# A change to a kernel

A Trainium2 kernel in Tile. Each change is traced through the code before it is run; then its result is given, and at the end why.

## The inputs

From the reference program:

~~~python
D_MODEL = 1024
BATCH = 1
SEQ = 256
DEPTH = 2
D_MIX = D_MODEL
HEAD_DIM = 64
DIFF_HEADS = D_MIX // 256
DIFF_QK_DIM = HEAD_DIM
DIFF_V_DIM = 2 * HEAD_DIM
DSA_HEADS = D_MIX // 256
DSA_DIM = HEAD_DIM
IDX_HEADS = D_MIX // 128
IDX_DIM = HEAD_DIM
FOX_HEADS = D_MIX // 256
FOX_DIM = HEAD_DIM
DIFF_WIDTH = DIFF_HEADS * DIFF_V_DIM
DSA_WIDTH = DSA_HEADS * DSA_DIM
FOX_WIDTH = FOX_HEADS * FOX_DIM
DSA_TOPK_MAX = 256
Q_BLOCK = 128
ROPE_THETA = 10000.0
LN_EPS = 1e-5
SUBLN_EPS = 1e-5
NEG_INF = -1e30
DEEPNORM_ALPHA = (2 * DEPTH) ** 0.25
DEEPNORM_BETA = (8 * DEPTH) ** -0.25
IDX_WEIGHT_SCALE = (IDX_HEADS * IDX_DIM) ** -0.5
VALUE_COLS = ('diff_v', 'dsa_v', 'fox_v')
IN_WIDTH = sum(n for _, n in IN_SPLITS)
CTX_LEN = 256
GRID_W = 64
EPS = 1e-6
D_CONV = 512
CONV_WIDTH = 31
GLA_HEADS = 4
GLA_DK = 64
GLA_DV = 128
GLA_QK = GLA_HEADS * GLA_DK
GLA_V = GLA_HEADS * GLA_DV
GLA_RANK = 16
GLA_GATE_NORM = 16.0
GLA_CHUNK = 64
ATT_HEADS = 8
ATT_KV_HEADS = 2
ATT_HD = 64
def setup_inputs(seed=0):
    out = dict(first_inputs(seed))
    for name, value in second_inputs(seed + 1).items():
        if name != "x":
            out[name + "_2"] = value
    return out
def setup_inputs(seed=0):
    import zlib
    import numpy as np
    out = dict(_drawn_inputs(seed))
    spreads = {}
    factors = {'b_f': 64.0,
     'lam_q1': 4.398,
     'lam_k1': 4.757,
     'lam_q2': 5.287,
     'g_subln': 8.0,
     'norm_g_2': 8.0,
     'b_mod_2': 6.679,
     'b_in_2': 8.0,
     'conv_dw_b_2': 8.0,
     'conv_ln_g_2': 8.0,
     'conv_ln_b_2': 8.0,
     'gla_b_gate_2': 8.0,
     'gla_norm_g_2': 8.0,
     'q_norm_g_2': 8.0,
     'k_norm_g_2': 8.0}
    for name, (base, spread) in spreads.items():
        noise = np.random.default_rng([zlib.crc32(name.encode()), seed]).standard_normal(out[name].shape)
        drawn = base * np.exp(spread * noise) if base else spread * noise
        out[name] = jnp.asarray(drawn.astype(out[name].dtype))
    for name, factor in factors.items():
        out[name] = (out[name] * factor).astype(out[name].dtype)
    return out
~~~

## The kernel

This version passes the check below. Parts that the changes do not touch are left out, as marked.

~~~python
import math
from contextlib import ExitStack
import numpy as np
import concourse.bass as bass
import concourse.tile as tile
from concourse import mybir
from concourse._compat import with_exitstack
F32 = mybir.dt.float32
F32R = mybir.dt.float32r
BF = mybir.dt.bfloat16
I32 = mybir.dt.int32
AF = mybir.ActivationFunctionType
OP = mybir.AluOpType
AX = mybir.AxisListType
PSUM = bass.MemoryType.PSUM
D = 1024
S = 256
KB = 8
NEG = -1e30
LOW = -3e38
ALPHA = 4 ** 0.25
KN = (5, 3, 4, 5, 2, 12, 6, 5, 4)
LOOK = (4, 2)
STEPS = ('A B ix0 E ix1 C ff ds0 ds1 D lam df0 df1 F G fo0 fo1 H h0 h1 I i0 i1', 'A B m1 ix0 E m2 ix1 C m3 ff ds0 ds1 D m4 lam df0 df1 F G m5 fo0 fo1 H h0 h1 I i0 i1')
_A = 'dsa_q dsa_k idx_k dsa_v idx_w fox_f'.split()
SPL1 = dict(diff_q=(0, 512), diff_k=(512, 512), diff_v=(1024, 512), dsa_q=(1536, 256), dsa_k=(1792, 64),
            dsa_v=(1856, 64), idx_q=(1920, 512), idx_k=(2432, 64), idx_w=(2496, 8), fox_q=(2504, 256),
            fox_k=(2760, 256), fox_v=(3016, 256), fox_f=(3272, 4), gate=(3276, 1024))
def units1():
    c = lambda *ns: [SPL1[n] for n in ns]
    u = {}
    for key, cols in (('A', c(*_A)), ('B', c('idx_q')), ('C', c('diff_q')), ('D', c('diff_k')), ('E', c('diff_v')),
                      ('H', [(3276, 512)]), ('I', [(3788, 512)])):
        u[key] = [(f'{key}{j}', 2 * j, 2, cols) for j in range(4)]
    u['F'] = [(f'F{2 * i + m}', 0, 8, [(SPL1[n][0] + 128 * m, 128)])
              for i, n in enumerate(('fox_q', 'fox_k')) for m in range(2)]
    u['G'] = [(f'G{j}', 4 * j, 4, c('fox_v')) for j in range(2)]
    return [e for st in STEPS[0].split() if st in u for e in u[st]]
def units1o():
    return [(f'O{c}{j}', 2 * j, 2, [(512 * c, 512)]) for c in range(2) for j in range(4)]
def ncols(cols):
    return sum(n for _, n in cols)
def pack(w, units):
    parts = []
    for _, k0, kk, cols in units:
        blk = w.reshape(-1, 128, w.shape[1])[k0:k0 + kk]
        blk = np.concatenate([blk[:, :, a:a + n] for a, n in cols], axis=2)
        parts.append(np.ascontiguousarray(blk.transpose(1, 0, 2)).reshape(-1))
    return np.concatenate(parts)
def unit_table(prefix, units, base):
    t = []
    for key, _, kk, cols in units:
# ... lines 53 to 56 left out
def bc(ap, shape):
    return ap.to_broadcast(shape)
class Ctx:
    pass
class WStream:
    def __init__(self, g, table, ahead_dma, ahead_split, f32):
        self.g, self.table = g, table
        self.idx = {t[0]: i for i, t in enumerate(table)}
# ... lines 65 to 69 left out
    def _dma(self):
# ... lines 71 to 74 left out
        t = g.sp.tile([128, kk * n], F32, name=f'wr_{key}', tag='wraw', bufs=g.RAW)
# ... lines 76 to 79 left out
    def _split(self):
# ... lines 81 to 85 left out
        wh = g.sp.tile([128, kk * n], F32R, name=f'wh_{key}', tag='wh', bufs=g.WB)
        wl = g.sp.tile([128, kk * n], F32R, name=f'wl_{key}', tag='wl', bufs=g.WB)
        g.nc.scalar.copy(wh, r)
# ... lines 89 to 117 left out
    for _ in range(3):
# ... lines 119 to 125 left out
def split_out(g, hi, lo, src, scale=1.0, scalar_ap=None):
    nc = g.nc
    sc = scalar_ap if scalar_ap is not None else scale
    nc.scalar.activation(hi, src, AF.Copy if scalar_ap is None else AF.Identity, scale=sc)
    return nc.vector.scalar_tensor_tensor(lo, src, sc, hi.bitcast(F32), op0=OP.mult, op1=OP.subtract)
def softmax_rows(g, ps, nh, K, scale, name):
    nc = g.nc
    mx = g.sp.tile([128, nh], F32, name=name + 'mx', tag='mx', bufs=6)
    nc.vector.tensor_reduce(mx, ps, axis=AX.X, op=OP.max)
    nb = g.sp.tile([128, nh], F32, name=name + 'nb', tag='nb', bufs=6)
    nc.vector.tensor_scalar(nb, mx, -scale, None, op0=OP.mult)
    return nb
def block1(g, l, xTh, xTl, xtok, W, last, extra=lambda c: None, pre_out=lambda: None, hold=None, each=lambda tb: None):
    nc, sp, pp = g.nc, g.sp, g.pp
    li = 0.8 - 0.6 * math.exp(-0.3 * l)
    P = lambda n: g.par(f'{n}{l}')
    idf, idb, msk = g.idf, g.idb, g.causal
    tbs = [slice(0, 128), slice(128, 256)]
    def gemm(key, n, post, nch=4, seq=False, fill=None):
        ps = [pp.tile([128, 512], F32, name=f'g{l}{key}{tb}', tag='gm', bufs=g.GM) for tb in range(2)]
        def part(tb, js):
            for j in js:
                wh, wl = W.get(f'{l}{key}{j}')
                nk = wh.shape[1]
# ... lines 150 to 156 left out
        for tb in range(2):
# ... lines 158 to 170 left out
        ps = pp.tile([128, 4, 128], F32, name=name + 'tp', tag='at', bufs=g.AT)
# ... lines 172 to 196 left out
        pt = pp.tile([128, 4, 128], F32, name=f'at{l}{tb}', tag='at', bufs=g.AT)
# ... lines 198 to 206 left out
    def idx_scores(tb):
        K = 128 * (tb + 1)
# ... lines 209 to 212 left out
        for hs in [range(p + o, p + o + 2 * hpb, 2) for o in range(0, 8, 2 * hpb) for p in range(2)]:
            ps = pp.tile([128, hpb, K], F32, name=f'is{l}{tb}{hs[0]}', tag='at', bufs=g.AT)
# ... lines 215 to 243 left out
    def attend(tb, nh, score, v_of, width, name, out):
        K = 128 * (tb + 1)
        nk = tb + 1
        sums = sp.tile([128, nh], F32, name=name + 'su', tag='su', bufs=4)
        po = pp.tile([128, nh, width], F32, name=name + 'po', tag='at', bufs=g.AT)
        for hs in (range(0, nh, 2), range(1, nh, 2)):
            n, h0 = len(hs), hs[0]
            ps = pp.tile([128, n, K], F32, name=f'{name}s{h0}', tag='at', bufs=g.AT)
            for j, h in enumerate(hs):
                score(ps[:, j, :], h, K)
            nb = softmax_rows(g, ps, n, K, 0.125, f'{name}{h0}')
            e = g.te([128, n, K], f'{name}e{h0}')
            for j, h in enumerate(hs):
                nc.scalar.activation(e[:, j, :], ps[:, j, :], AF.Exp, bias=nb[:, j:j + 1], scale=0.125,
                                     accum_out=sums[:, h:h + 1])
            pT = pp.tile([128, n, nk, 128], F32, name=f'{name}t{h0}', tag='at', bufs=g.AT)
# ... lines 260 to 262 left out
            eT = g.te([128, n, nk, 128], f'{name}T{h0}')
# ... lines 264 to 269 left out
        nc.tensor.matmul(ps, idb, msk, start=False, stop=True)
    def dsa(tb, sel):
# ... lines 272 to 275 left out
        def out(po, sums):
            rc = sp.tile([128, 4], F32, name=f'drc{l}{tb}', tag='rc', bufs=4)
# ... lines 278 to 286 left out
    def scalars():
# ... lines 288 to 293 left out
        le = sp.tile([128, 2], F32, name=f'le{l}', tag='le', bufs=1)
# ... lines 295 to 301 left out
    def diff(tb, nlam):
        K, nk = 128 * (tb + 1), tb + 1
        po = pp.tile([128, 4, 128], F32, name=f'dfo{l}{tb}', tag='at', bufs=g.AT)
        sums = sp.tile([128, 4, 2], F32, name=f'dfs{l}{tb}', tag='dfs', bufs=2)
        rcs = sp.tile([128, 4, 2], F32, name=f'dfr{l}{tb}', tag='dfr', bufs=2)
        hpg = 512 // K
        for h0 in range(0, 4, hpg):
            es, nbs = [], []
            for m in range(2):
                r = slice(64 * m, 64 * m + 64)
                ps = pp.tile([128, hpg, K], F32, name=f'df{l}{tb}{h0}{m}', tag='at', bufs=g.AT)
# ... lines 313 to 317 left out
                nb = softmax_rows(g, ps, hpg, K, 0.125, f'df{l}{tb}{h0}{m}')
                e = g.te([128, hpg, K], f'dfe{l}{tb}{h0}{m}')
                for j in range(hpg):
                    nc.scalar.activation(e[:, j, :], ps[:, j, :], AF.Exp, bias=nb[:, j:j + 1], scale=0.125,
                                         accum_out=sums[:, h0 + j, m:m + 1])
# ... lines 323 to 325 left out
            pT = pp.tile([128, hpg, nk, 128], F32, name=f'dft{l}{tb}{h0}', tag='at', bufs=g.AT)
# ... lines 327 to 333 left out
            eT = g.te([128, hpg, nk, 128], f'dfT{l}{tb}{h0}')
# ... lines 335 to 369 left out
        ps = pp.tile([4, 256], F32, name=f'fc{l}', tag='at', bufs=g.AT)
# ... lines 371 to 374 left out
    def fox(tb):
# ... lines 376 to 381 left out
        def out(po, sums):
            rc = sp.tile([128, 4], F32, name=f'frc{l}{tb}', tag='rc', bufs=4)
# ... lines 384 to 394 left out
            ps = pp.tile([128, 512], F32, name=f'gF{l}{i}', tag='gm', bufs=g.GM)
# ... lines 396 to 400 left out
        nc.scalar.activation(tg, ps, AF.Tanh, scale=0.5)
# ... lines 402 to 405 left out
        pt = pp.tile([128, 4, 128], F32, name=f'mt{l}{c}{tb}', tag='at', bufs=g.AT)
# ... lines 407 to 422 left out
        I=lambda: gemm('I', 512, lambda ps, tb: silu(1, ps, tb)),
# ... lines 424 to 433 left out
    for st in STEPS[l].split():
# ... lines 435 to 452 left out
    def norm(tb):
        y = mixed[:, tb, :]
        nm = sp.tile([128, 1], F32, name=f'nm{l}{tb}', tag='nm', bufs=2)
# ... lines 456 to 458 left out
        nc.scalar.activation(sq, y, AF.Square, bias=nm, accum_out=ss)
        r = rsqrt(g, ss, 1, 1.0 / 1024, 1e-5, f'ln{l}{tb}')
        for c in range(2):
            cs = slice(512 * c, 512 * c + 512)
            nc.vector.tensor_scalar(y[:, cs], y[:, cs], nm, r, op0=OP.add, op1=OP.mult)
            pt = pp.tile([128, 4, 128], F32, name=f'yt{l}{tb}{c}', tag='at', bufs=g.AT)
# ... lines 465 to 467 left out
            if last:
                for i in range(4):
                    k = 4 * c + i
                    nc.scalar.activation(nxT[:, k, tbs[tb]], pt[:, i, :], AF.Identity, scale=lg[:, k:k + 1],
                                         bias=lb[:, k:k + 1])
# ... lines 473 to 489 left out
    def out_add(ps, c, tb):
        cs = slice(512 * c, 512 * c + 512)
        nc.vector.scalar_tensor_tensor(mixed[:, tb, cs], xtok[:, tb, cs], ALPHA, ps, op0=OP.mult, op1=OP.add,
                                       accum_out=s2[tb][:, c:c + 1])
    pss = [pp.tile([128, 512], F32, name=f'go{l}{tb}0', tag='gm', bufs=g.GM) for tb in range(2)]
    for j in range(4):
        for tb in range(2):
            out_mm(pss[tb], 0, [j], tb)
    for tb in range(2):
        out_add(pss[tb], 0, tb)
    for tb in range(2):
        ps = pp.tile([128, 512], F32, name=f'go{l}{tb}1', tag='gm', bufs=g.GM)
# ... lines 502 to 504 left out
    for tb in range(2):
# ... lines 506 to 521 left out
def units_in2():
# ... lines 523 to 528 left out
    akv = [O2['ak'], (O2['lf'][0], 32), O2['av']]
# ... lines 530 to 551 left out
TAPS = (3, 5)
TAPG = 5
def mod_unit(g, l, W, c, whole=False):
    nc, sp, pp = g.nc, g.sp, g.pp
    n = 2 if whole else 4
    ps = pp.tile([n, 512], F32, name=f'mod{l}{c}', tag='gm', bufs=g.GM)
# ... lines 558 to 571 left out
    pt = pp.tile([128, 4, 2], F32, name=f'modt{l}{c}', tag='at', bufs=g.AT)
    for i in range(4):
        nc.tensor.matmul(pt[:, i, :], r[:, 128 * i:128 * i + 128], g.idf[0:2, 0:2] if whole else g.sel4, start=True, stop=True)
    nc.vector.tensor_add(g.mod[l][:, 4 * c:4 * c + 4, :], pt,
                         g.bmod[l][:, 4 * c:4 * c + 4, None].to_broadcast([128, 4, 2]))
    if c in (2, 3):
        k = slice(4 * (c - 2), 4 * (c - 2) + 4)
        nc.vector.scalar_tensor_tensor(g.modA[l][:, k], g.mod[l][:, 4 * c:4 * c + 4, :], 1.0,
                                       g.ng[l][:, k, None].to_broadcast([128, 4, 2]), op0=OP.add, op1=OP.mult)
def norm_prep(g, l, seqs, hT, a, n):
    nc, sp, pp = g.nc, g.sp, g.pp
    nm = f'np{l}{seqs[0][1]}{a}'
    nb, ns = n // 128, len(seqs)
    ss = pp.tile([128, ns * nb], F32, name=nm + 'ss', tag='at', bufs=g.AT)
    nk = 512 // n
    for j, (sT, w) in enumerate(seqs):
        pr = g.t2([128, 2, 256], f'{nm}pr{j}')
        for i in range(8 // nk):
            q = g.t2([128, nk, n], f'{nm}q{j}{i}')
            nc.scalar.activation(q, sT[:, nk * i:nk * i + nk, a:a + n], AF.Square)
# ... lines 592 to 597 left out
            if nk == 4:
                nc.vector.tensor_add(q[:, 2], q[:, 2], q[:, 3])
                nc.vector.tensor_add(p, p, q[:, 2])
        for b in range(nb):
            c = nb * j + b
            for i in range(2):
                nc.tensor.matmul(ss[:, c:c + 1], pr[:, i, 128 * b:128 * b + 128], g.ones[:, 0:1], start=i == 0, stop=i == 1)
    y = rsqrt(g, ss, ns * nb, 1.0 / 1024, 1e-6, nm)
    rb = pp.tile([128, ns * n], F32, name=nm + 'rb', tag='at', bufs=g.AT)
    for c in range(ns * nb):
        nc.tensor.matmul(rb[:, 128 * c:128 * c + 128], y[:, c:c + 1].to_broadcast([128, 128]), g.idf, start=True, stop=True)
    for j, (sT, w) in enumerate(seqs):
        ts = slice(256 * w + a, 256 * w + a + n)
        for k in range(0, 8, nk):
            x = g.t2([128, nk, n], f'{nm}x{j}{k}')
            for i in range(nk):
                sh = g.mod[l][:, k + i, w:w + 1]
                hh, hl = (t[(k + i) // 4][:, (k + i) % 4, ts] for t in hT)
                nc.vector.scalar_tensor_tensor(x[:, i], sT[:, k + i, a:a + n], g.modA[l][:, k + i, w:w + 1],
                                               rb[:, n * j:n * j + n], op0=OP.mult, op1=OP.mult)
                nc.scalar.activation(hh, x[:, i], AF.Identity, bias=sh)
                nc.vector.scalar_tensor_tensor(hl, x[:, i], sh, hh.bitcast(F32), op0=OP.add, op1=OP.subtract)
def new_hT(g, l):
    return [[g.k8([128, 4, 512], f'hT{s}{i}_{l}', F32R) for i in range(2)] for s in 'hl']
def block2(g, l, hT, res_of, W, out=None, fill=lambda i: None):
    nc, sp, pp = g.nc, g.sp, g.pp
    full = l == 0
    T0, NT = (0, 512) if full else (256, 256)
    TB = range(4) if full else range(2, 4)
    tks = slice(T0, 512)
    idf = g.idf
    b_all, hb = g.bin[l], g.hbin[l]
    blk = lambda n, i: slice(BLK[n] + i, BLK[n] + i + 1)
    t2 = lambda nm, w=512, dt=F32: g.t2([128, w], f'{nm}_{l}', dt)
    k8 = lambda nm, sh, dt=F32: g.k8(sh, f'{nm}_{l}', dt)
    tgt = lambda nm: sp.tile([128, NT], F32, name=f'{nm}_{l}', tag='tg', bufs=4)
    hTh, hTl = hT
    def fm(key, ts=tks):
        wh, wl = W.get(f'{l}{key}')
        n = ts.stop - ts.start
        ps = pp.tile([128, 512], F32, name=f'f{l}{key}', tag='gm', bufs=g.GM)
        for k in range(8):
            mm3(nc, ps[:, :n], wh[:, k], wl[:, k], hTh[k // 4][:, k % 4, ts], hTl[k // 4][:, k % 4, ts], k == 0, k == 7)
        return ps[:, :n]
    def tm(key, nch, tbs, n, post, seq=False):
        ps = {tb: pp.tile([128, 512], F32, name=f't{l}{key}{tb}', tag='gm', bufs=g.GM) for tb in tbs}
        def part(tb, js):
            c = slice(128 * tb, 128 * tb + 128)
            for j in js:
                wh, wl = W.get(f'{l}{key}{j}')
                for kk in range(wh.shape[1]):
# ... lines 649 to 651 left out
        h = 0 if seq else nch // 2
        for j in range(h):
            for tb in tbs:
                part(tb, [j])
        for tb in tbs:
            part(tb, range(h, nch))
            post(ps[tb][:, :n], tb)
    def row(nm, n, parts=128):
        t = sp.tile([parts, n], F32, name=f'{nm}_{l}', tag='row', bufs=g.ROW)
# ... lines 661 to 672 stand in the diff
        nc.scalar.activation(sq, src, AF.Square)
        nc.vector.tensor_reduce(ss, sq.rearrange("p (h d) -> p h d", d=64), axis=AX.X, op=OP.add)
    def rope2(x, nh, tb, which, nm):
        cos, sin = g.rope2[l][:, which, 0, tb], g.rope2[l][:, which, 1, tb]
        t = t2(nm + 'rt', 64 * nh)
        v5 = lambda a: a.rearrange("p (h a f d) -> p h a f d", a=2, f=2, d=16)
        s4 = sin.rearrange("p (a f d) -> p a f d", a=2, f=2)
        for f in range(2):
            nc.vector.tensor_mul(v5(t)[:, :, :, f, :], v5(x)[:, :, :, 1 - f, :],
                                 s4[:, None, :, f, :].to_broadcast([128, nh, 2, 16]))
        x3 = x.rearrange("p (h d) -> p h d", d=64)
        nc.vector.tensor_mul(x3, x3, cos[:, None, :].to_broadcast([128, nh, 64]))
        nc.vector.tensor_add(x, x, t)
    def gain(x, nh, which):
        x3 = x.rearrange("p (h d) -> p h d", d=64)
        nc.vector.tensor_mul(x3, x3, g.qkg[l][:, which, None, :].to_broadcast([128, nh, 64]))
    kss = sp.tile([128, 8], F32, name=f'kss{l}', tag='kss', bufs=1)
    kbs = []
# ... lines 691 to 697 stand in the diff
        nc.scalar.copy(lrT[0:32, 128 * tb:128 * tb + 128], pt)
        qk_sq(kb, 2, kss[:, 2 * tb:2 * tb + 2], f'k{tb}')
        ksl = kss[:, 2 * tb:2 * tb + 2]
        ky = rsqrt(g, ksl, 2, 1.0 / 64, 1e-6, f'kn{l}{tb}')
        k3 = kb.rearrange("p (h d) -> p h d", d=64)
        nc.vector.tensor_mul(k3, k3, ky[:, :, None].to_broadcast([128, 2, 64]))
        if tb < 2:
            gain(kb, 2, 1)
        else:
            rope2(kb, 2, tb - 2, 1, f'k{tb}')
        kd = t2(f'kd{tb}', 256)
        nc.vector.tensor_copy(kd.rearrange("p (a b d) -> p a b d", a=2, b=2), k3[:, :, None, :].to_broadcast([128, 2, 2, 64]))
# ... lines 710 to 716 stand in the diff
        qsl = rs[:, tb, :]
        qk_sq(qb, 8, qsl, f'q{tb}')
        y = rsqrt(g, qsl, 8, 1.0 / 64, 1e-6, f'qn{l}{tb}')
        nc.vector.tensor_scalar(qsl, y, 0.125, None, op0=OP.mult)
        if tb < 2:
# ... lines 722 to 732 stand in the diff
    tm('AKV', 3, (2, 3), 288, post_k, seq=full)
    if full:
        tm('AQ', 4, (0, 1), 512, post_q)
    tm('AQ', 4, (2, 3), 512, post_q, seq=full)
    NS = NT // 256
    upad, ucv = [], []
    for i in range(4):
        pv = fm(f'Va{i}')
        pg = fm(f'Vb{i}')
        up = sp.tile([128, NS, 286], F32, name=f'up{l}{i}', tag='up', bufs=g.UP)
# ... lines 743 to 746 left out
        nc.scalar.activation(tg, pg, AF.Tanh, scale=0.5, bias=hb[:, blk('glu', i)])
# ... lines 748 to 752 left out
    def conv_taps():
        for i in range(4):
            ucv.append(sp.tile([128, NT], F32, name=f'ucv{l}{i}', tag='up', bufs=g.UP))
            o = ucv[i].rearrange("p (s t) -> p s t", t=256)
            for j in range(31):
                src = upad[i][:, :, j:j + 256]
                if j == 0:
                    yield nc.vector.tensor_scalar(o, src, dw[:, i, 0:1], g.dwb[l][:, i:i + 1], op0=OP.mult, op1=OP.add)
                else:
                    yield nc.vector.scalar_tensor_tensor(o, src, dw[:, i, j:j + 1], o, op0=OP.mult, op1=OP.add)
    taps = conv_taps()
    def some_taps(n, anchor):
        for _ in range(n):
# ... lines 766 to 814 stand in the diff
        nc.scalar.activation(qkT[:, 2 + mb, :], ps, AF.Identity, bias=b_all[:, blk('gk', mb)])
    for mb in range(2):
        ps = fm(f'GQ{mb}')
        nc.scalar.activation(qkT[:, mb, tks], ps, AF.Identity, scale=0.125, bias=g.bq8[l][:, mb:mb + 1])
    gv = k8('gv', [128, 4, 512])
    for t in ((0, 1), (2, 3)):
        tm('GV', 4, t, 512, lambda ps, tb: nc.vector.tensor_add(gv[:, tb, :], ps, gvb), seq=t[0] == 0)
    st2 = g.t2([128, 2, 2, 128], f'sts{l}')
    sts = [st2[:, d] for d in range(2)]
    def gla(part):
        need_o = full or part == 1
        tsl = slice(256 * part, 256 * part + 256)
        gw = k8(f'gw{part}', [128, 2048]) if part else gw0
        of = gw[:, 0:1024].rearrange("p (t h e) -> p t h e", t=2, h=4)
        la = [t2(f'la{part}{tb}') for tb in range(2)]
        me = [t2(f'me{part}{tb}') for tb in range(2)]
        for tb in range(2):
            z = pp.tile([128, 512], F32, name=f'z{l}{part}{tb}', tag='at', bufs=g.AT)
            c = 256 * part + 128 * tb
            nc.tensor.matmul(z, lrT[:, c:c + 128], wup, start=True, stop=True)
            nc.vector.tensor_scalar(la[tb], z, 0.0, None, op0=OP.min)
            nc.vector.scalar_tensor_tensor(me[tb], la[tb], 2.0, z, op0=OP.mult, op1=OP.subtract)
            ex = nc.scalar.activation(me[tb], me[tb], AF.Exp)
        for tb in range(2):
            ln = nc.scalar.activation(me[tb], me[tb], AF.Ln, bias=1.0)
            g.after(ln, ex)
            nc.vector.tensor_sub(la[tb], la[tb], me[tb])
        for d in range(2):
            nm = f'gl{l}{part}{d}'
            cum = pp.tile([128, 2, 256], F32, name=nm + 'cum', tag='at', bufs=g.AT)
            for pr in range(2):
                for tb in range(2):
                    c0 = 256 * d + 128 * pr
                    nc.tensor.matmul(cum[:, pr, 128 * tb:128 * tb + 128], la[tb][:, c0:c0 + 128], g.gmask[:, d, :],
# ... lines 849 to 853 left out
            nc.scalar.activation(dec, last, AF.Exp, scale=1.0 / 16)
            r3 = lambda t: t.rearrange("p (r t) -> p r t", r=2)
            ks = t2(nm + 'ks')
            nc.vector.tensor_sub(ks.rearrange("p (r c t) -> p r c t", r=2, c=4),
                                 last[:, :, :, None].to_broadcast([128, 2, 4, 64]), cum4)
            nc.scalar.activation(ks, ks, AF.Exp, scale=1.0 / 16)
            nc.vector.tensor_mul(r3(ks), r3(ks), qkT[:, 2:4, tsl])
            if need_o:
                qi, ki = r3(t2(nm + 'qi')), r3(t2(nm + 'ki'))
                nc.scalar.activation(qi, cum, AF.Exp, scale=1.0 / 16)
                nc.scalar.activation(ki, cum, AF.Exp, scale=-1.0 / 16)
                nc.vector.tensor_mul(qi, qi, qkT[:, 0:2, tsl])
                nc.vector.tensor_mul(ki, ki, qkT[:, 2:4, tsl])
            pt = pp.tile([128, 2, 2, 128], F32, name=nm + 'ktp', tag='at', bufs=g.AT)
            for tb in range(2):
                for pr in range(2):
                    nc.tensor.transpose(pt[:, tb, pr, :], r3(ks)[:, pr, 128 * tb:128 * tb + 128], idf)
            kt = t2(nm + 'kt').rearrange("p (a b c) -> p a b c", a=2, b=2)
            nc.scalar.copy(kt, pt)
            pc = [pp.tile([128, 2, 2, 128], F32, name=f'{nm}c{par}', tag='at', bufs=g.AT) for par in range(2)]
            for par in range(2):
                r = slice(64 * par, 64 * par + 64)
                for tb in range(2):
                    for h in range(4):
                        pr, hf = divmod(h, 2)
                        nc.tensor.matmul(pc[par][64 * hf:64 * hf + 64, tb, pr, :], kt[r, tb, pr, 64 * hf:64 * hf + 64],
                                         gv[r, 2 * part + tb, 128 * h:128 * h + 128], start=True, stop=True)
            order = [3, 2, 1, 0] if d else [0, 1, 2, 3]
            S = gw[:, 1024:1792].rearrange("p (i r e) -> p i r e", i=3, r=2)
            before = [sts[d] if part else None] + [S[:, i] for i in range(3)]
            for i, c in enumerate(order):
                if part and i == 3:
# ... lines 886 to 897 left out
            for hf in range(2):
                pa = pp.tile([128, 4, 128], F32, name=f'{nm}a{hf}', tag='at', bufs=g.AT)
                r = slice(64 * hf, 64 * hf + 64)
                for tb in range(2):
                    c = slice(128 * tb, 128 * tb + 128)
# ... lines 903 to 907 left out
            for hf in range(2):
                po = pp.tile([128, 2, 2, 128], F32, name=f'{nm}o{hf}', tag='at', bufs=g.AT)
# ... lines 910 to 928 left out
        nm = f'gn{l}{part}'
# ... lines 930 to 934 left out
        for tb in range(2):
            nc.vector.tensor_mul(of[:, tb], of[:, tb], y[:, 4 * tb:4 * tb + 4, None].to_broadcast([128, 4, 128]))
            pt = pp.tile([128, 4, 128], F32, name=f'{nm}t{tb}', tag='at', bufs=g.AT)
# ... lines 938 to 958 left out
    def branch(bi, n, o, yh, yl, ntaps):
        for i in range(4):
            for mb in range(2):
                f = 2 * i + mb
                pm = fm(f'{n}_{f}')
# ... lines 964 to 970 left out
            for mb in range(2):
                f = 2 * i + mb
                a = acc[f // 4][:, f % 4, :]
                py = pp.tile([128, 512], F32, name=f'y{o}{l}{f}', tag='gm', bufs=g.GM)
                for k in range(4):
                    c = slice(128 * mb, 128 * mb + 128)
                    mm3(nc, py[:, :NT], wh[:, k, c], wl[:, k, c], yh[:, k, :], yl[:, k, :], k == 0, k == 3)
                if bi == 0:
                    last = nc.vector.scalar_tensor_tensor(a, sg[mb], 1.0, py[:, :NT], op0=OP.add, op1=OP.mult)
                else:
                    nc.vector.scalar_tensor_tensor(sg[mb], sg[mb], 1.0, py[:, :NT], op0=OP.add, op1=OP.mult)
                    last = nc.vector.tensor_add(a, a, sg[mb])
                some_taps(ntaps, last)
    def conv_finish():
        for _ in taps:
            pass
        ns = []
        for tb in range(NT // 128):
            pt = pp.tile([128, 4, 128], F32, name=f'cvt{l}{tb}', tag='at', bufs=g.AT)
            for f in range(4):
                nc.tensor.transpose(pt[:, f, :], ucv[f][:, 128 * tb:128 * tb + 128], idf)
            st = sp.tile([128, 6], F32, name=f'cvs{l}{tb}', tag='cvs', bufs=4)
            nc.vector.bn_stats(st, pt.rearrange("p f t -> p (f t)"))
            mv = sp.tile([128, 2], F32, name=f'cvm{l}{tb}', tag='cvm', bufs=4)
            nc.vector.bn_aggr(mv, st)
            y = rsqrt(g, mv[:, 1:2], 1, 1.0, 1e-6, f'cv{l}{tb}')
            n = t2(f'cvn{tb}')
            nc.vector.tensor_scalar(n, pt.rearrange("p f t -> p (f t)"), mv[:, 0:1], y, op0=OP.subtract, op1=OP.mult)
            ns.append(n)
        for f in range(4):
            pt = pp.tile([128, NT], F32, name=f'cvb{l}{f}', tag='at', bufs=g.AT)
            for tb in range(NT // 128):
                nc.tensor.transpose(pt[:, 128 * tb:128 * tb + 128], ns[tb][:, 128 * f:128 * f + 128], idf)
            tz = t2(f'cvz{f}', NT)
            nc.scalar.activation(tz, pt, AF.Tanh, scale=g.hclg[l][:, f:f + 1], bias=g.hclb[l][:, f:f + 1])
# ... lines 1006 to 1008 left out
    q = k8('qag', [128, 4, NT])
    gw0 = k8('gw0', [128, 2048])
    yh, yl = yk8('ag')
    acc = [k8(f'acc{i}', [128, 4, NT]) for i in range(2)]
    gate_split('ag', lambda f: aoT[:, f, :], 1.0, q, yh, yl)
    branch(0, 'm3', 'oa', yh, yl, TAPG)
    with g.tc.high_priority(g.tc.cur_priority - p0):
        goT = k8('goT', [128, 4, NT])
        gla(0)
        gla(1)
    q = k8('qgg', [128, 4, NT])
# ... lines 1020 to 1026 left out
    mh = [k8(f'mgh{i}', [128, 4, NT], F32R) for i in range(2)]
    ml = [k8(f'mgl{i}', [128, 4, NT], F32R) for i in range(2)]
# ... lines 1029 to 1032 left out
    for f in range(8):
        wh, wl = W.get(f'{l}o{f}')
        ps = pp.tile([128, 512], F32, name=f'po{l}{f}', tag='gm', bufs=g.GM)
        for k in range(8):
            mm3(nc, ps[:, :NT], wh[:, k], wl[:, k], mh[k // 4][:, k % 4, :], ml[k // 4][:, k % 4, :], k == 0, k == 7)
        nc.vector.scalar_tensor_tensor(xT[:, f, :], ps[:, NT - 256:NT], g.mod[l][:, 16 + f, 1:2], xT[:, f, :],
# ... lines 1039 to 1045 left out
def rope_tab1():
    inv = np.float32(10000.0) ** (-np.arange(0, 64, 2, dtype=np.float32) / np.float32(64))
    ang = np.arange(256, dtype=np.float32)[:, None] * inv[None, :].astype(np.float32)
    c, s = np.cos(ang).astype(np.float32), np.sin(ang).astype(np.float32)
    t = np.stack([np.concatenate([c, c], 1), np.concatenate([-s, s], 1)], axis=1)
    return t.reshape(2, 128, 2, 64).transpose(1, 0, 2, 3).reshape(128, 256)
def rope_tab2():
    t = np.arange(256)
    fr = np.float32(10000.0) ** (-np.arange(16, dtype=np.float32) / np.float32(16))
    ar = (t // 64).astype(np.float32)[:, None] * fr
    ac = (t % 64).astype(np.float32)[:, None] * fr
    c = np.concatenate([np.cos(ar), np.cos(ar), np.cos(ac), np.cos(ac)], 1)
# ... lines 1058 to 1064 stand in the diff
    hs = np.zeros((128, 4, 128), np.float32)
    for h in range(4):
# ... lines 1067 to 1073 stand in the diff
def fm(v):
    return v.reshape(-1, 128).T
def rows(v):
    return np.broadcast_to(v.reshape(1, -1), (128, v.size))
PAR1 = [(f'{n}{l}', w) for l in range(2) for n, w in (('bf', 4), ('gs', 1), ('lng', 8), ('lnb', 8), ('lam', 256))]
PAR2 = [(f'{n}{l}', w) for l in range(2) for n, w in
        (('ng', 8), ('bmod', 24), ('bin', NBLK), ('dw', 124), ('dwb', 4), ('clg', 4), ('clb', 4), ('ggn', 1),
         ('qkg', 128))] + [('cc', 16)]
def par1(inp):
    out = []
    for l in range(2):
        out += [rows(inp['b_f'][l]), fm(inp['g_subln'][l]), fm(inp['ln_g'][l]), fm(inp['ln_b'][l]),
                rows(np.concatenate([inp[n][l] for n in ('lam_q1', 'lam_k1', 'lam_q2', 'lam_k2')]))]
    return np.ascontiguousarray(np.concatenate(out, axis=1))
def par2(inp):
    out = []
    for l in range(2):
        b = inp['b_in_2'][l]
        bb = np.concatenate([b[O2[n][0]:O2[n][0] + O2[n][1]] for n in BLK])
        dw = inp['conv_dw_w_2'][l].T.reshape(4, 128, 31).transpose(1, 0, 2).reshape(128, 124)
        out += [fm(inp['norm_g_2'][l]), fm(inp['b_mod_2'][l]), fm(bb), dw, fm(inp['conv_dw_b_2'][l]),
                fm(inp['conv_ln_g_2'][l]), fm(inp['conv_ln_b_2'][l]), fm(inp['gla_norm_g_2'][l]),
                rows(np.concatenate([inp['q_norm_g_2'][l], inp['k_norm_g_2'][l]]))]
    out.append(np.stack([fm(inp['c_ctx_2']), fm(inp['c_2'][0])], axis=2).reshape(128, 16))
    return np.ascontiguousarray(np.concatenate(out, axis=1))
def rowpar(inp):
# ... lines 1100 to 1104 left out
    return np.ascontiguousarray(np.concatenate(out))
def wup(inp):
    w = np.zeros((2, 33, 512), np.float32)
# ... lines 1108 to 1111 left out
def xT_layout(x):
    return np.ascontiguousarray(x.T.reshape(8, 128, 256).transpose(1, 0, 2)).reshape(128, 2048)
def host_arrays(inp):
    h = dict(xt=xT_layout(inp['x'][0]), xtok=inp['x'][0], ctxt=xT_layout(inp['ctx_2'][0]), cst=consts(CST),
             par1=par1(inp), par2=par2(inp), rowp=rowpar(inp), wup=wup(inp))
    for i, lst in enumerate(CST1):
# ... lines 1118 to 1130 left out
    for nm, w in lst:
        v[nm] = tile_[:, o:o + w]
        o += w
    return v
def width(lst):
    return sum(w for _, w in lst)
def setup(ctx, tc, ins):
    g = type('G', (), {})()
    nc = g.nc = tc.nc
    g.tc = tc
    cp = g.cp = ctx.enter_context(tc.tile_pool(name="cst", bufs=1))
    g.pp = ctx.enter_context(tc.tile_pool(name="psum", bufs=4, space=PSUM))
    sp = g.sp = ctx.enter_context(tc.tile_pool(name="act", bufs=1))
    g.GM, g.AT, g.RAW, g.WB, g.ROW, g.K8, g.T2, g.UP, g.TE = KN
    g.k8 = lambda shape, name, dt=F32: sp.tile(shape, dt, name=name, tag='k8', bufs=g.K8)
    g.te = lambda shape, name, dt=F32: sp.tile(shape, dt, name=name, tag='te', bufs=g.TE)
    g.t2 = lambda shape, name, dt=F32: sp.tile(shape, dt, name=name, tag='t2', bufs=g.T2)
    g.dram = ctx.enter_context(tc.tile_pool(name="dram", bufs=1, space=bass.MemoryType.DRAM))
    nosync = mybir.DependencyInfo(mybir.DependencyClass.NoSync, mybir.DependencyReason.DATA)
    g.after = lambda a, b: tc.add_manual_dep(a.ins, b.ins.name, nosync, reason="one engine, this order")
# ... lines 1151 to 1157 stand in the diff
    return g
def setup1(g, ins, W):
    nc = g.nc
    v = {}
    def load(nm, lst, more=0):
        c = g.sp.tile([128, width(lst) + more], F32, name=nm, tag='up', bufs=g.UP)
        nc.sync.dma_start(c[:, 0:width(lst)], ins[nm])
        v.update(views(c, lst))
        return c
# ... lines 1167 to 1169 left out
    nc.vector.tensor_copy(g.idb, g.idf)
    g.causal = c[:, width(CST1[0]):].bitcast(BF)
    def more():
        load('cst11', CST1[1])
        g.tri, g.cmul, g.clow = v['tri'], v['cmul'], v['clow']
# ... lines 1175 to 1182 left out
    g.lnrow = ins['rowp'][0:2048][None, :].to_broadcast([128, 2048])
def setup_mod(g, ins, W):
    nc, cp = g.nc, g.cp
    pt = cp.tile([128, width(PAR2)], F32, name="par2")
# ... lines 1187 to 1197 left out
    nc.scalar.activation(t, v['cc'], AF.Tanh, scale=0.5)
# ... lines 1199 to 1204 left out
def setup2(g, ins):
# ... lines 1206 to 1211 left out
    g.hbin, g.bq8, g.hclg, g.hclb, g.ggn, g.rope2 = [], [], [], [], [], []
    for l in L:
        def scaled(src, s, nm):
            t = cp.tile([128, src.shape[1]], F32, name=f'{nm}{l}')
# ... lines 1216 to 1222 left out
        g.rope2.append(None)
    g.rowsrc = {}
    rp = ins['rowp']
    for i, (n, o, w) in enumerate((('gvb', 0, 512), ('aqb', 512, 512), ('akvb', 1024, 288))):
        g.rowsrc[n] = lambda l, o=o, w=w: rp[2048 + 1312 * l + o:2048 + 1312 * l + o + w][None, :].to_broadcast([128, w])
    g.rowsrc['wup'] = lambda l: ins['wup'][l]
def rope2_tables(g, l):
    nc = g.nc
    r = g.t2([128, 2, 2, 2, 64], f'rope2_{l}')
    g.rope2[l] = r
# ... lines 1233 to 1235 left out
        for tb in range(2):
# ... lines 1237 to 1239 left out
def load_x(g, ins, W):
    nc = g.nc
    x32 = g.k8([128, 8, 256], 'x0T')
    xTh = g.k8([128, 8, 256], 'xTh0', F32R)
    xTl = g.k8([128, 8, 256], 'xTl0', F32R)
# ... lines 1245 to 1256 left out
def table(src, prefix, units):
    t, _ = unit_table(prefix, units, 0)
# ... lines 1259 to 1261 left out
    for w, nm, kk in (('wc', 'oc', 4), ('wg', 'og', 4), ('wa', 'oa', 4), ('wo', 'o', 8)):
# ... lines 1263 to 1268 left out
def program(ctx, tc, ins, out, parts=(1, 2)):
# ... lines 1270 to 1288 left out
    for l in range(2):
        t2 = tables2(ins, l)
        o = [t2[f'{l}{k}'] for k in ORDER2]
        tab += o[:3] + m1[0] + o[3:-8] + m1[1] + o[-8:] + m1[2] if l == 0 else o
    W = WStream(g, tab, LOOK[0], LOOK[1], f32)
# ... lines 1294 to 1299 left out
    def loaded(src, nm, key=None):
# ... lines 1301 to 1317 left out
    if 1 in parts:
        xTh, xTl = load_x(g, ins, W)
        setup1(g, ins, W)
        st = block1(g, 0, xTh, xTl, lambda: load_xtok(g, ins, W), W, False)
# ... lines 1322 to 1344 left out
def kernel(**inputs):
# ... lines 1346 to 1350 left out
    ins = {k[3:-5]: nc.dram_tensor(k, a.shape, mybir.dt.from_np(a.dtype), kind="ExternalInput").ap()
# ... lines 1352 to 1358 left out
~~~

## The check

Each version is built for the chip and then run in the instruction-level simulator with its race detector on. The run must end, and the outputs must be finite and agree with the reference within bounds. A version can fail by a data race, a semaphore race, a deadlock, NaN or inf, wrong values, a read of memory that it has not written, or a refusal by the build. The simulator fills memory that was never written with NaN and refuses most reads of bytes that still belong to an earlier tile. Tile gives a tile its slot at its first write; tiles of one tag take their slots in the order in which the code first writes them, while other ready work may be reordered; a deadlock over slots is found when the kernel is built.

## Change 1, to the kernel above

~~~diff
--- before.py
+++ after.py
@@ -661,12 +661,13 @@
         g.after(nc.sync.dma_start(t, g.rowsrc[nm](l)), W.last)
         return t
     akvb, aqb, wup, gvb = row('akvb', 288), row('aqb', 512), row('wup', 512, 33), row('gvb', 512)
-    akv = k8('akv', [128, 2048])
-    avt = akv[:, 0:512].rearrange("p (t d) -> p t d", t=4)
-    akT = akv[:, 512:1536].rearrange("p (a t) -> p a t", a=2)
+    av2 = k8('av2', [128, 4, 2, 128])
+    nc.gpsimd.memset(av2[:, :, :, 64:128], 2.0)
+    k12 = k8('k12', [128, 2, 2, 512], F32R)
+    nc.vector.tensor_copy(k12[64:72, 1], g.ones[64:72, 0:1, None].to_broadcast([8, 2, 512]))
     lrT = sp.tile([33, 512], F32, name=f'lrT{l}', tag='lrT', bufs=1)
     nc.gpsimd.memset(lrT[32:33, :], 1.0)
-    aqT = k8('aqT', [128, 4, NT])
+    qtok = k8('qtok', [128, NT // 128, 512])
     rs = sp.tile([128, 4, 8], F32, name=f'rs{l}', tag='rs', bufs=1)
     def qk_sq(src, nh, ss, nm):
         sq = t2(nm + 'sq', 64 * nh)
@@ -691,7 +692,8 @@
     def post_k(ps, tb):
         kl = t2(f'kb{tb}', 160)
         nc.vector.tensor_add(kl, ps[:, 0:160], akvb[:, 0:160])
-        nc.vector.tensor_add(avt[:, tb, :], ps[:, 160:288], akvb[:, 160:288])
+        nc.vector.tensor_add(av2[:, tb, :, 0:64], ps[:, 160:288].rearrange("p (a d) -> p a d", a=2),
+                             akvb[:, 160:288].rearrange("p (a d) -> p a d", a=2))
         kb = kl[:, 0:128]
         pt = pp.tile([32, 128], F32, name=f'lrt{l}{tb}', tag='at', bufs=g.AT)
         nc.tensor.transpose(pt, kl[:, 128:160], idf)
@@ -710,7 +712,10 @@
         pt = pp.tile([128, 2, 128], F32, name=f'akt{l}{tb}', tag='at', bufs=g.AT)
         for i in range(2):
             nc.tensor.transpose(pt[:, i, :], kd[:, 128 * i:128 * i + 128], idf)
-        nc.scalar.copy(akT[:, :, 128 * tb:128 * tb + 128], pt)
+        ts = slice(128 * tb, 128 * tb + 128)
+        nc.scalar.copy(k12[:, 0, :, ts], pt)
+        nc.scalar.copy(k12[0:64, 1, :, ts], pt[0:64])
+        nc.vector.tensor_sub(k12[64:128, 0, :, ts], pt[64:128], k12[64:128, 0, :, ts].bitcast(F32))
     def post_q(ps, tb):
         qb = t2(f'qb{tb}')
         nc.vector.tensor_add(qb, ps, aqb)
@@ -722,11 +727,8 @@
             gain(qb, 8, 0)
         else:
             rope2(qb, 8, tb - 2, 0, f'q{tb}')
-        pt = pp.tile([128, 4, 128], F32, name=f'aqt{l}{tb}', tag='at', bufs=g.AT)
-        for i in range(4):
-            nc.tensor.transpose(pt[:, i, :], qb[:, 128 * i:128 * i + 128], idf)
-        c = 128 * tb - T0
-        nc.scalar.copy(aqT[:, :, c:c + 128], pt)
+        nc.vector.tensor_mul(qtok[:, tb - TB[0]].rearrange("p (h d) -> p h d", d=64), qb.rearrange("p (h d) -> p h d", d=64),
+                             qsl[:, :, None].to_broadcast([128, 8, 64]))
     aoT = k8('aoT', [128, 4, NT])
     tm('AKV', 3, (0, 1), 288, post_k)
     fill(0)
@@ -766,49 +768,68 @@
             t = next(taps, None)
             if t is not None:
                 g.after(t, anchor)
-    def attend2(tb):
-        part = tb // 2
-        K = 256 if part == 0 else 512
-        nk = K // 128
-        groups = [(0, 2), (1, 3), (4, 6), (5, 7)] if part == 0 else [(h,) for h in range(8)]
-        nm = f'at{l}{tb}'
+    def scores(tb, kv):
+        nm = f'at{l}{tb}{kv}'
+        K = 256 if tb < 2 else 512
+        q = qtok[:, tb - TB[0]].rearrange("p (h d) -> p h d", d=64)
+        qd = g.te([128, 4, 2, 64], nm + 'qd')
+        nc.scalar.copy(qd, q[:, 4 * kv:4 * kv + 4, None, :].to_broadcast([128, 4, 2, 64]))
+        pq = pp.tile([128, 4, 128], F32, name=nm + 'q', tag='at', bufs=g.AT)
+        for h in range(4):
+            nc.tensor.transpose(pq[:, h, :], qd[:, h].rearrange("p a d -> p (a d)"), idf)
+        q1 = g.te([128, 4, 128], nm + 'q1', F32R)
+        q2 = g.te([128, 4, 128], nm + 'q2', F32R)
+        nc.scalar.copy(q1, pq)
+        nc.vector.tensor_sub(q2[0:64], pq[0:64], q1[0:64].bitcast(F32))
+        mx = sp.tile([128, 4], F32, name=nm + 'mx', tag='mx', bufs=6)
+        yield q1, q2
+        n = 512 // K
+        for h in range(0, 4, n):
+            ps = pp.tile([128, n, K], F32, name=f'{nm}s{h}', tag='at', bufs=g.AT)
+            for j in range(n):
+                nc.tensor.matmul(ps[:, j, :], q1[:, h + j, :], k12[:, 0, kv, 0:K], start=True, stop=False)
+                nc.tensor.matmul(ps[:, j, :], q2[0:64, h + j, :], k12[0:64, 1, kv, 0:K], start=False, stop=True)
+            some_taps(TAPS[l], nc.vector.tensor_reduce(mx[:, h:h + n], ps, axis=AX.X, op=OP.max))
+            if h + n < 4:
+                yield
+        ms = sp.tile([128, 2, 4], F32R, name=nm + 'ms', tag='nb', bufs=6)
+        nc.vector.tensor_scalar(ms[:, 0], mx, -1.0, None, op0=OP.mult)
+        nc.vector.scalar_tensor_tensor(ms[:, 1], mx, -1.0, ms[:, 0].bitcast(F32), op0=OP.mult, op1=OP.subtract)
+        pm = pp.tile([8, 128], F32, name=nm + 'mt', tag='at', bufs=g.AT)
+        nc.tensor.transpose(pm, ms.bitcast(F32).rearrange("p a h -> p (a h)"), idf)
+        nc.vector.tensor_mul(q2[64:72], pm[:, None, :].to_broadcast([8, 4, 128]),
+                             g.hm[0:8, :, None].to_broadcast([8, 4, 128]))
+        yield
+    def weigh(tb, kv, q1, q2):
+        nm = f'at{l}{tb}{kv}'
+        nk = 2 if tb < 2 else 4
+        po = pp.tile([128, 4, 128], F32, name=nm + 'po', tag='gm', bufs=g.GM)
+        for b in range(nk):
+            bs = slice(128 * b, 128 * b + 128)
+            pe = pp.tile([128, 4, 128], F32, name=f'{nm}e{b}', tag='at', bufs=g.AT)
+            nc.tensor.matmul(pe, k12[:, 0, kv, bs], q1, start=True, stop=False)
+            nc.tensor.matmul(pe, k12[0:72, 1, kv, bs], q2[0:72], start=False, stop=True)
+            e = g.te([128, 4, 128], f'{nm}x{b}')
+            nc.scalar.activation(e, pe, AF.Exp)
+            nc.tensor.matmul(po, av2[:, b, kv, :], e, start=b == 0, stop=b == nk - 1)
+            if b < nk - 1:
+                yield
+        rc = t2(nm + 'rc').rearrange("p (h t) -> p h t", t=128)
+        nc.vector.reciprocal(rc[0:64], po[64:128])
         c = 128 * tb - T0
-        sums = sp.tile([128, 8], F32, name=nm + 'su', tag='asu', bufs=2)
-        po = pp.tile([128, 8, 64], F32, name=nm + 'po', tag='at', bufs=g.AT)
-        for hs in groups:
-            n, h0 = len(hs), hs[0]
-            ps = pp.tile([128, n, K], F32, name=f'{nm}s{h0}', tag='at', bufs=g.AT)
-            for j, h in enumerate(hs):
-                r = slice(64 * (h % 2), 64 * (h % 2) + 64)
-                nc.tensor.matmul(ps[:, j, :], aqT[r, h // 2, c:c + 128], akT[r, h // 4, 0:K], start=True, stop=True)
-            mx = sp.tile([128, n], F32, name=f'{nm}mx{h0}', tag='mx', bufs=6)
-            some_taps(TAPS[l], nc.vector.tensor_reduce(mx, ps, axis=AX.X, op=OP.max))
-            nb = sp.tile([128, n], F32, name=f'{nm}nb{h0}', tag='nb', bufs=6)
-            rsl = rs[:, tb, h0:h0 + 2 * n - 1:2]
-            nc.vector.scalar_tensor_tensor(nb, mx, -1.0, rsl, op0=OP.mult, op1=OP.mult)
-            e = g.te([128, n, K], f'{nm}e{h0}')
-            for j, h in enumerate(hs):
-                nc.scalar.activation(e[:, j, :], ps[:, j, :], AF.Exp, bias=nb[:, j:j + 1], scale=rs[:, tb, h:h + 1],
-                                     accum_out=sums[:, h:h + 1])
-            pT = pp.tile([128, n, nk, 128], F32, name=f'{nm}t{h0}', tag='at', bufs=g.AT)
-            for j in range(n):
-                for b in range(nk):
-                    nc.tensor.transpose(pT[:, j, b, :], e[:, j, 128 * b:128 * b + 128], idf)
-            eT = g.te([128, n, nk, 128], f'{nm}T{h0}')
-            nc.scalar.copy(eT, pT)
-            for j, h in enumerate(hs):
-                for b in range(nk):
-                    nc.tensor.matmul(po[:, h, :], eT[:, j, b, :], avt[:, b, 64 * (h // 4):64 * (h // 4) + 64], start=b == 0,
-                                     stop=b == nk - 1)
-        nc.vector.reciprocal(sums, sums)
-        o = t2(nm + 'o')
-        nc.vector.tensor_mul(o.rearrange("p (h d) -> p h d", d=64), po, sums[:, :, None].to_broadcast([128, 8, 64]))
-        pt = pp.tile([128, 4, 128], F32, name=nm + 'ot', tag='at', bufs=g.AT)
-        for i in range(4):
-            nc.tensor.transpose(pt[:, i, :], o[:, 128 * i:128 * i + 128], idf)
-        nc.scalar.activation(aoT[:, :, c:c + 128], pt, AF.Copy, scale=0.5)
-    for tb in TB:
-        attend2(tb)
+        for f in range(2):
+            nc.vector.tensor_mul(aoT[64 * f:64 * f + 64, 2 * kv:2 * kv + 2, c:c + 128], po[0:64, f::2, :], rc[0:64, f::2, :])
+        yield
+    prev = iter(())
+    for tb, kv in [(tb, kv) for tb in TB for kv in range(2)]:
+        nxt = scores(tb, kv)
+        qs = next(nxt)
+        for st in range(4):
+            next(prev, None)
+            next(nxt, None)
+        prev = weigh(tb, kv, *qs)
+    for _ in prev:
+        pass
     qkT = k8('qkT', [128, 4, 512])
     for mb in range(2):
         ps = fm(f'GK{mb}', ts=slice(0, 512))
@@ -1058,7 +1079,7 @@
     s = np.concatenate([-np.sin(ar), np.sin(ar), -np.sin(ac), np.sin(ac)], 1)
     return np.stack([c, s]).reshape(2, 2, 128, 64).transpose(2, 0, 1, 3).reshape(128, 256)
 CST1 = [[('rope1', 256)], [('tri', 128), ('cmul', 128), ('clow', 128), ('causal', 128)], [('hsel', 512)]]
-CST = [('ident', 128), ('ones', 128), ('rope2', 256), ('gmask', 256), ('sel4', 2)]
+CST = [('ident', 128), ('ones', 128), ('rope2', 256), ('gmask', 256), ('sel4', 2), ('hm', 4)]
 def consts(lst):
     i = np.arange(128)
     le = (i[:, None] <= i[None, :])
@@ -1067,7 +1088,8 @@
         hs[h, h] = 1
     same = (i[:, None] // 64) == (i[None, :] // 64)
     gm = np.concatenate([le & same, le.T & same], axis=1)
-    d = dict(ident=np.eye(128), tri=le, ones=np.ones((128, 128)), cmul=le.T, clow=np.where(le.T, 0, LOW),
+    hm = np.stack([i % 4 == h for h in range(4)], 1)
+    d = dict(hm=hm, ident=np.eye(128), tri=le, ones=np.ones((128, 128)), cmul=le.T, clow=np.where(le.T, 0, LOW),
              causal=np.where(le.T, 0, NEG), rope1=rope_tab1(), hsel=hs.reshape(128, 512), rope2=rope_tab2(),
              gmask=gm, sel4=np.stack([i % 2 == 0, i % 2 == 1], 1))
     return np.concatenate([d[n].astype(np.float32) for n, _ in lst], axis=1)
@@ -1151,7 +1173,7 @@
     c = cp.tile([128, width(CST)], F32, name="cst")
     g.load_cst = lambda: nc.sync.dma_start(c, ins['cst'])
     v = views(c, CST)
-    g.idf, g.ones, g.sel4 = v['ident'], v['ones'], v['sel4'][0:4]
+    g.idf, g.ones, g.sel4, g.hm = v['ident'], v['ones'], v['sel4'][0:4], v['hm']
     g.gmask = v['gmask'].rearrange("p (a t) -> p a t", a=2)
     g.rope2c = v['rope2'].rearrange("p (a t d) -> p a t d", a=2, t=2)
     g.idb = cp.tile([128, 128], BF, name="idb")
~~~

### Trace

1. The diff, hunk by hunk.
 - Setup: `akv` (views `avt`, `akT`) becomes `av2` [128,4,2,128] and `k12` [128,2,2,512] F32R. `aqT` becomes `qtok` [128,NT/128,512]. All use tag k8.
 - `post_k`: V goes into `av2[..., 0:64]`. K goes into `k12` through two scalar copies and a subtract.
 - `post_q`: the transposes and the `aqt` PSUM tile go, and a scaled multiply writes `qtok`.
 - `attend2` is replaced by generators `scores` (tags te, at, mx, nb) and `weigh` (tags gm, at, te, t2), interleaved by a driver loop.
 - Constants: `hm`, 4 columns, is appended to `CST` and viewed as `g.hm`.

2. k8 sizes. `k12` is 2·2·512 = 2048 fp32 elements, 8192 bytes, the size of the old `akv` and of `gw0`. `av2` is 1024 elements. There were three k8 tiles here (`akv`, `aqT`, `aoT`) and there are now four, against K8 = 12. The tag maximum does not grow. Whether twelve suffice later rests on release points partly in left-out lines, and nothing printed shows a shortage.

3. Who writes `k12`? `kd` holds each KV head twice, so `pt[:, i, :]` has the key dims on partitions 0-63 and again on 64-127. Plane 0 receives the rounded K on all partitions, then `tensor_sub(k12[64:128, 0...], pt[64:128], k12[64:128, 0...])` leaves the remainder on the upper half. Plane 1 has the rounded K on 0-63 and ones on 64-71. `weigh` reads `k12[0:72, 1, ...]`, and rows 72-127 of plane 1 are never read. The tb loop covers columns 0-511 through `tm('AKV')` for (0,1) and (2,3). The subtract has one PSUM input and one SBUF input, which the Trainium skill's PSUM page permits. All bytes are written before use.

4. Are the products right? `q1` is the rounded q on both halves, so q1·plane0 = qh·kh + qh·kl. `q2[0:64]`·plane1 adds ql·kh. The factor 0.125·y is already in `qtok` through `qsl`, matching the old `rs` scale. This agrees with the old scores.

5. Does the max land on the right head? `ms` flattens to column a·4+h, and its transpose puts that index on partitions 0-7. `hm[i,h] = (i%4==h)` passes row i only to head i%4. Rows 64-71 of `q2` meet ones in `k12`, so the exponent receives hi + lo of −max for its own head. `hm` has a column in `CST`, an entry in `d`, and width follows the list. That closes.

6. Output. `av2[..., 64:128]` is 2.0, so `po[64:128]` is twice the row sum and its reciprocal carries the old 0.5. `po[0:64, f::2, :]` takes heads f and f+2, landing at partitions 64f in chunks 2kv and 2kv+1, which is head 4kv+f at chunk (4kv+f)//2. Shapes are [64,2,128] on all three operands. `po` is 512 fp32, one bank. Each of these vector operations has at most one PSUM tensor input.

7. Now tag te, `TE` = 4 (last entry of `KN`; the diff leaves it alone). `scores` first-writes `qd`, `q1`, `q2`. `weigh` first-writes one `e` per b. The driver runs `qs = next(nxt)` for pair n+1 before the first `next(prev)` on `weigh` for pair n. Among the tiles of pairs n and n+1, the first-write order of te is therefore: q1(n), q2(n), qd(n+1), q1(n+1), q2(n+1), x0(n), x1(n), and so on; for n > 0 the x tiles of pair n-1 come between q2(n) and qd(n+1).

8. Can x0(n) get a slot? Take pair 0, tb=0, nk=2. qd0, q1_0, q2_0 take three slots and qd_1 the fourth. q1_1 takes qd0's slot after its transposes, and q2_1 takes qd_1's. Live now: q1_0, q2_0, q1_1, q2_1, four of four. x0 must wait for one. The pair-1 tiles are read in `weigh` of pair 1, later. q1_0 and q2_0 are freed after the b=1 matmuls into `pe`. Those do not depend on x0, so they may be moved ahead if an at bank is free. With `AT` = 3, at order is pe0, the ps of pair 1, pe1. Three banks hold them, so the matmuls into pe1 can go first. This trip can escape.

9. Take tb=2, kv=0, n → nk=4, K=512, with kv=1 as the following pair. Live te tiles before x0: q1(2,0), q2(2,0), q1(2,1), q2(2,1), again four. The last readers of q1(2,0) and q2(2,0) are the matmuls into pe3. First-write order on tag at is pe0, s0, pe1, s1, pe2, s2, pe3. pe0 is freed only by `nc.scalar.activation(e, pe, AF.Exp)` writing x0. pe1 and pe2 likewise wait for x1 and x2, which follow x0 in te order. s0 and s1 are freed by their reductions. So pe0, pe1 and pe2 fill all three at banks, and neither s2 nor pe3 can be first written.

10. Is there another way out? x0 waits for a te slot. The te slots of pair (2,0) wait for the pe3 matmuls. pe3 waits for an at bank, and the banks wait for x0. The te slots of pair (2,1) wait for its own `weigh`, whose x tiles follow x0 in the same tag. Could q2(2,1) be written after x0 instead? No: tiles of one tag are first written in code order, and `nc.vector.tensor_sub(q2[0:64], ...)` precedes the generator's first yield. `po` is in gm with five bufs and does not enter the cycle. Reordering of ready work cannot break it, since nothing in the cycle is ready.

11. The other layer runs the same loop on tb 2 and 3 with nk=4, so the same cycle stands there. `g.after` on taps adds only ordering on one engine and frees no slot.

12. Weighing. The arithmetic, layouts and operands close. The te demand of two live q1/q2 pairs plus an exponential tile exceeds four slots, and for nk=4 the three at banks remove the only escape. That cycle holds on every schedule, and the build's scheduling should be where it shows. The forecast is a deadlock over slots.

Verdict before the run: it deadlocks (chance of passing: 4 in 100).

### Result

The version deadlocked.

~~~text
DeadlockException: Deadlock detected!
Tile lrT1_8487 (needed by I-8488, InstMemset from kernel.py::669) is waiting for a slot of tag 'lrT' of pool 'act' (bufs=1); all of that tag's slots are held by lrT0_3960.
Tile wh_0GV1_5402 (needed by I-5404, InstTensorCopy from kernel.py::88) is waiting for a slot of tag 'wh' of pool 'act' (bufs=5); all of that tag's slots are held by wh_0GK0_4721, wh_0GK1_4752, wh_0GQ0_5306, wh_0GQ1_5338, wh_0GV0_5370.
Tile wr_0ag1_5447 (needed by I-5448, InstDMACopy from kernel.py::76) is waiting for a slot of tag 'wraw' of pool 'act' (bufs=4); all of that tag's slots are held by wr_0GV1_5336, wr_0GV2_5368, wr_0GV3_5400, wr_0ag0_5435.
Tile at020x0_5064 (needed by I-5065, InstActivation from kernel.py::813) is waiting for a slot of tag 'te' of pool 'act' (bufs=4); all of that tag's slots are held by at020q1_4991, at020q2_4992, at021q1_5055, at021q2_5056.
Tile at021s2_5093 (needed by I-5094, InstMatmult from kernel.py::790) is waiting for a slot of tag 'at' of pool 'psum' (bufs=3); all of that tag's slots are held by at020e0_5061, at020e1_5074, at020e2_5087.
If the tiles on a line above must be live at the same time, raise bufs= for their tag or give some of them another tag.
  line 1376, in kernel: with tile.TileContext(nc) as tc:
~~~

## Trying a fix

Steps 9 and 10 found this: `at020x0` waits on the four `te` slots of pairs `at020` and `at021`, while `at021s2` waits on three `at` banks holding `at020e0` to `at020e2`. The exponentials need a slot that no q pair holds; tag `t2` supplies one without more space.

~~~diff
--- before.py
+++ after.py
@@ -810,5 +810,5 @@
             nc.tensor.matmul(pe, k12[:, 0, kv, bs], q1, start=True, stop=False)
             nc.tensor.matmul(pe, k12[0:72, 1, kv, bs], q2[0:72], start=False, stop=True)
-            e = g.te([128, 4, 128], f'{nm}x{b}')
+            e = g.t2([128, 4, 128], f'{nm}x{b}')
             nc.scalar.activation(e, pe, AF.Exp)
             nc.tensor.matmul(po, av2[:, b, kv, :], e, start=b == 0, stop=b == nk - 1)
~~~

Each exponential then frees its `at` bank without a `te` slot, and its own `t2` slot returns after the matmul into `po`. The next `qd` waits in `te` only for a `weigh` that precedes it in code. Tag `t2` has six slots of the same 2048 bytes, so space does not grow. The risks are `t2` tiles held across the loop by left-out lines, and a later fault in values or `k8` slots that the deadlock hid. Chance of passing: 82 in 100.

The patched version passed the check.

The run confirms that the build finds slots for every tile and that races and values pass the check; the patched version was not run on a chip. The patch cures the fault for the check: the cycle through `te` is gone and the interleaving stays. It gives up `t2` slots, which the exponentials now share with `rc` and other work. The forecast's worry about `t2` tiles in left-out lines did not come true.

## Why change 1 failed

The stated build rule decides the case: a tile gets its slot at its first write, and the tiles of one tag are first written in code order. Before the change, `attend2` wrote and consumed each `e` and `eT` inside one group of heads, so no `te` tile had to outlive the next group's tiles. The driver's `qs = next(nxt)` ended that by keeping two pairs of `q1` and `q2` live.

On a chip. The build stops while the instructions are being ordered, so no program exists and nothing reaches a chip.

The trace in hindsight. Steps 7 to 10 decided it, above all step 9, and they hold: the message prints the holders and waiters that they predict.

Step 8's escape for nk=2 also agrees with the message, since the first stuck pair is (2,0). With nk=2 the last reader of `q1` and `q2` is the second `pe`, which fits beside e0 and s0 in three banks; with nk=4 it is the fourth.

Step 2 left the `k8` count partly on left-out lines. The message lists no `k8` wait, and the patched version builds with `K8` still 12. Step 11's claim for the other layer follows from `TB = range(2, 4)`, but no run showed that cycle by itself; the patched line serves both layers.

To carry over. When a change interleaves two generators, list each tag's first writes in driver order and count the tiles of both stages still awaiting a later read. Then check whether the tile that frees them can get its slot, at the longest inner loop as well as the shortest.
